# A change to a kernel

A Trainium2 kernel in Tile. Each change is traced through the code before it is run; then its result is given, and at the end why.

## The inputs

From the reference program:

~~~python
D_MODEL = 1024
BATCH = 1
SEQ = 256
DEPTH = 2
GRID_W = 64
CTX_LEN = 256
EPS = 1e-6
NEG_INF = -1e30
CHUNK = 128
SGU_GROUPS = 4
SGU_CH = 128
SGU_WIDTH = SGU_GROUPS * SGU_CH
HEAD_DIM = 64
N_Q_HEADS = 8
N_KV_HEADS = 2
Q_PER_KV = N_Q_HEADS // N_KV_HEADS
ATTN_WIDTH = N_Q_HEADS * HEAD_DIM
KV_WIDTH = N_KV_HEADS * HEAD_DIM
WINDOW = 128
ATTN_BLOCK = 128
ATTN_SCALE = HEAD_DIM ** -0.5
ROPE_BASE = 10000.0
ROPE_FREQS = HEAD_DIM // 4
EVEN_SPLITS = (SGU_WIDTH, 2 * SGU_WIDTH, 2 * SGU_WIDTH + ATTN_WIDTH, 2 * SGU_WIDTH + ATTN_WIDTH + KV_WIDTH)
IN_EVEN = 2 * SGU_WIDTH + ATTN_WIDTH + 2 * KV_WIDTH
MIX_EVEN = SGU_WIDTH + ATTN_WIDTH
D_RNN = 1280
LRU_BLOCKS = 10
LRU_BLOCK = D_RNN // LRU_BLOCKS
CONV_W = 4
CONV_LEFT = 2
LRU_C = 8.0
D_FF = 2816
N_EXPERTS = 8
TOP_K = 2
N_EVEN = (DEPTH + 1) // 2
N_ODD = DEPTH // 2
kernel_name = "hybrid_sgu_swa_rglru_moe_dit_block"
~~~

The reference program's inputs, by name, type and shape:

~~~text
x: float32 [1, 256, 1024]
c: float32 [1, 1024]
ctx: float32 [1, 256, 1024]
c_ctx: float32 [1024]
ada_w_e: float32 [1, 1024, 6144]
ada_b_e: float32 [1, 6144]
norm1_e: float32 [1, 1024]
norm2_e: float32 [1, 1024]
w_in_e: float32 [1, 1024, 1792]
sgu_w: float32 [1, 4, 128, 128]
sgu_b: float32 [1, 4, 128]
attn_sink: float32 [1, 8]
w_out_e: float32 [1, 1024, 1024]
ffn_w1: float32 [1, 1024, 2816]
ffn_w3: float32 [1, 1024, 2816]
ffn_w2: float32 [1, 2816, 1024]
ada_w_o: float32 [1, 1024, 6144]
ada_b_o: float32 [1, 6144]
norm1_o: float32 [1, 1024]
norm2_o: float32 [1, 1024]
w_in_o: float32 [1, 1024, 2560]
conv_w: float32 [1, 4, 1280]
conv_b: float32 [1, 1280]
lru_wa: float32 [1, 2, 10, 128, 128]
lru_ba: float32 [1, 2, 1280]
lru_wx: float32 [1, 2, 10, 128, 128]
lru_bx: float32 [1, 2, 1280]
lru_lambda: float32 [1, 2, 1280]
w_out_o: float32 [1, 1280, 1024]
router_w: float32 [1, 1024, 8]
moe_w1: float32 [1, 8, 1024, 2816]
moe_w3: float32 [1, 8, 1024, 2816]
moe_w2: float32 [1, 8, 2816, 1024]
final_norm: float32 [1024]
~~~

## The kernel

This version passes the check below. Parts that the changes do not touch are left out, as marked.

~~~python
import math
from contextlib import ExitStack
import numpy as np
import concourse.bass as bass
import concourse.tile as tile
from concourse import mybir
from concourse._compat import with_exitstack
from concourse.bass import ds
F32 = mybir.dt.float32
F32R = mybir.dt.float32r
I32 = mybir.dt.int32
U32 = mybir.dt.uint32
AF = mybir.ActivationFunctionType
ALU = mybir.AluOpType
AX = mybir.AxisListType
PSUM = bass.MemoryType.PSUM
P = 128
D = 1024
KT = D // P
NT = 4
EPS = 1e-6
D_FF = 2816
D_RNN = 1280
NB = 10
NE = 8
GRID_W = 64
ROPE_FREQS = 16
SWAP16 = [(i + 16) % 32 for i in range(32)]
C_SEL2 = 0
C_SELB = C_SEL2 + 2
C_LT = C_SELB + 256
C_ONE = C_LT + 128
C_SLOT = C_ONE + 128
C_E8 = C_SLOT + 128
C_TOT = C_E8 + 8
C_MASK = C_TOT
C_COS = C_MASK + 256
C_SIN = C_COS + 256
C_ID = C_SIN + 256
C_ALL = C_ID + 128
def shape_constants():
# ... lines 42 to 56 left out
    for p in range(P):
# ... lines 58 to 60 left out
        c[p, C_COS:C_COS + 256] = np.cos(ang)
        c[p, C_SIN:C_SIN + 256] = np.sin(ang) * (1.0 if half else -1.0)
    c[:, C_SLOT:C_SLOT + 128] = i[None, :]
    c[:, C_E8:C_E8 + 8] = np.arange(8)
    return c
class Stream:
    def __init__(self, nc, units, slots, hslots, tag):
        self.nc, self.units, self.slots, self.hslots, self.tag = nc, units, slots, hslots, tag
        self.halves = [(i, j) for i, u in enumerate(units) if u["cut"] for j in range(2)]
        self.n_dma = self.n_split = self.n_used = self.n_get = self.n_half = self.cur = 0
        self.rt, self.hl, self.freed = {}, {}, set()
        self.behind = None
    def pump_dma(self, n=None):
        while self.n_dma < (n or len(self.units)):
            i = self.n_dma
            pool, before = self.slots(i)
            if pool is None or before is not None and before not in self.freed:
                return
            pool, tag = pool
            t = pool.tile([P, 2048], F32, tag=tag, name=f"raw{self.tag}{i}")
            for dst, src in self.units[i]["parts"](t):
                self.nc.sync.dma_start(dst, src)
            self.rt[i] = t
            self.n_dma += 1
    def pump(self):
        self.pump_dma()
        while self.n_split < len(self.halves):
            i, j = self.halves[self.n_split]
            pool, before = self.hslots(self.n_split)
            if i >= self.n_dma or pool is None or before is not None and before >= self.n_used:
                return
            h, l = [pool.tile([P, 1024], F32R, tag=k, name=f"{k}{self.tag}{i}{j}") for k in ("wh", "wl")]
            for hv, lv, src in self.units[i]["cut"](h, l, self.rt[i], j):
                sp = (self.nc.scalar.copy(hv, src),
                      self.nc.vector.tensor_tensor(lv, src, hv.bitcast(F32), op=ALU.subtract))
                if self.behind:
                    self.behind(*sp)
            self.hl[i, j] = (h, l)
            self.n_split += 1
            if j == 1:
                del self.rt[i]
                self.freed.add(i)
                self.pump_dma()
    def get(self, *keys, n=1, pump=True):
        self.n_used += self.cur
        self.cur = n
        if pump:
            self.pump()
        r = []
        for _ in range(n):
            i = self.n_get
            assert self.units[i]["key"] in keys, (self.units[i]["key"], keys)
            r.append(self.hl.pop((i, self.n_half)))
            self.n_half += 1
            if self.n_half == 2:
                self.n_half, self.n_get = 0, i + 1
        return r if n > 1 else r[0]
    def get_raw(self, key):
        i = self.n_get
        assert self.units[i]["key"] == key, (self.units[i]["key"], key)
        self.n_used += self.cur
        self.cur = 0
        self.n_get += 1
        self.pump()
        return self.rt.pop(i)
    def done_raw(self, pump=True):
        self.freed.add(self.n_get - 1)
        self.pump() if pump else self.pump_dma()
def by_rows(h, l, r, j):
    return [(h, l, r[:, 1024 * j:1024 * j + 1024])]
def by_columns(h, l, r, j):
    src = r.rearrange("p (k f) -> p k f", k=8)[:, :, 128 * j:128 * j + 128]
    return [tuple(t.rearrange("p (k f) -> p k f", k=8) for t in (h, l)) + (src,)]
def kunit(key, w, k0, nk, c0, ncol, cut=by_rows):
    def parts(t):
        dst = t[:, :nk * ncol].rearrange("p (k f) -> p k f", k=nk)
        src = w[k0 * P:(k0 + nk) * P, c0:c0 + ncol].rearrange("(k p) f -> p k f", p=P)
        return [(dst, src)]
    return dict(key=key, parts=parts, cut=cut)
def cunit(key, w, c0):
    return kunit(key, w, 0, 8, c0, 256, by_columns)
def views(hl, nk):
    return tuple(t.rearrange("p (k f) -> p k f", k=nk) for t in hl)
@with_exitstack
def tile_block(ctx, tc, a, out):
    nc = tc.nc
    V, S, T = nc.vector, nc.scalar, nc.tensor
    HALF_FF = D_FF // 256
    GW = [512] * 5 + [256]
    units = []
    we, wo = a["ada_w_e"][0], a["ada_w_o"][0]
    def ada_units(name, w, n):
        for u in range(2):
            units.append(kunit((name, n, u), w, 4 * u, 4, 512 * n, 512, None))
    def q_cut(h, l, r, j):
        src = r.rearrange("p (k a h d) -> p k a h d", k=4, a=2, h=4)[:, 2 * j:2 * j + 2]
        hv, lv = [t.rearrange("p (k h a d) -> p k h a d", k=2, h=4, a=2) for t in (h, l)]
        return [(hv[:, :, :, i], lv[:, :, :, i], src[:, :, i]) for i in range(2)]
    def woe_unit(u):
        w = a["w_out_e"][0]
        def parts(t):
            r = []
            for c in range(2):
                for i in range(2):
                    r0 = 512 + 256 * i + 64 * (2 * u + c)
                    r.append((t[64 * i:64 * i + 64, D * c:D * c + D], w[r0:r0 + 64, :]))
            return r
        return dict(key=("woe", 2 + u), parts=parts, cut=by_rows)
    def lru_unit(b):
        def parts(t):
            r = []
            for d in range(2):
                for j, w in enumerate((a["lru_wa"][0], a["lru_wx"][0])):
                    o = 256 * (2 * d + j)
                    r.append((t[:, o:o + 256].rearrange("p (h f) -> p h f", h=2),
                              w[d, 2 * b:2 * b + 2].rearrange("h p f -> p h f")))
            return r
        return dict(key=("lru", b), parts=parts, cut=None)
    def moe_p_units(e, g, w1, w3):
        r = []
        for nm, w in (("m1", w1), ("m3", w3)):
            if GW[g] == 512:
                r += [kunit((nm, e, g, u), w, 4 * u, 4, 512 * g, 512) for u in range(2)]
            else:
                r.append(kunit((nm, e, g, 0), w, 0, 8, 512 * g, 256))
        return r
    def moe_o_units(e, g, w2):
        return [kunit(("m2", e, g, u), w2, 4 * g + 2 * u, 2, 0, D) for u in range(GW[g] // 256)]
    win, wio = a["w_in_e"][0], a["w_in_o"][0]
    f1, f3, f2 = a["ffn_w1"][0], a["ffn_w3"][0], a["ffn_w2"][0]
    m1, m3, m2 = a["moe_w1"][0], a["moe_w3"][0], a["moe_w2"][0]
    e1_units = [kunit(("v", u), win, 4 * u, 4, 512, 512) for u in range(2)]
    e1_units += [cunit(("u", u), win, 256 * u) for u in range(2)]
# ... lines 194 to 198 left out
    for i, un in enumerate(e1_units):
        units.append(un)
        for n in ((1, 3), (4,), (5,), (6,), (7,), (8,), (9,), ())[i]:
            ada_units("ae", we, n)
    units.append(kunit(("woe", 1), a["w_out_e"][0], 2, 2, 0, D))
    units += [woe_unit(u) for u in range(2)]
    for n in (10, 11):
        ada_units("ae", we, n)
    AO = list(range(12))
    for g in range(HALF_FF + 1):
# ... lines 209 to 211 left out
        if g > 0:
            units.append(kunit(("f2", g - 1), f2, 2 * (g - 1), 2, 0, D))
    ada_units("ao", wo, AO[HALF_FF])
    ODD = [("gate", 0), ("gate", 1), ("rec", 0), ("gate", 2), ("lru", 0), ("rec", 1), ("rec", 2), ("lru", 1), ("gate", 3), ("rec", 3), ("lru", 2), ("rec", 4), ("lru", 3), ("gate", 4), ("lru", 4)]
    for k, b in ODD:
        units.append(lru_unit(b) if k == "lru" else cunit((k, b), wio, (D_RNN if k == "rec" else 0) + 256 * b))
    WHOLE = 3
    units += [kunit(("woo", b), a["w_out_o"][0], 2 * b, 2, 0, D, by_rows if b >= WHOLE else None)
              for b in range(NB // 2)]
    n_dense = len(units)
    steps = [(e, g) for e in range(NE) for g in range(6)]
    for k in range(len(steps) + 1):
        if k < len(steps):
            e, g = steps[k]
            units += moe_p_units(e, g, m1[e], m3[e])
        if k > 0:
            e, g = steps[k - 1]
            units += moe_o_units(e, g, m2[e])
    NRAW, NRAW_B = 4, 6
    NRAW_MOE = NRAW + NRAW_B + 1
    HA, HB = 4, 5
    cp = ctx.enter_context(tc.tile_pool(name="const", bufs=1))
    small = ctx.enter_context(tc.tile_pool(name="small", bufs=2))
    rawp = ctx.enter_context(tc.tile_pool(name="raw", bufs=NRAW))
    hlp = ctx.enter_context(tc.tile_pool(name="hl", bufs=HA))
    pp = ctx.enter_context(tc.tile_pool(name="ps", bufs=1, space=PSUM))
    ctr = [0]
    def nm(s):
        ctr[0] += 1
        return f"{s}_{ctr[0]}"
    def bank(tag, bufs):
        return pp.tile([P, 512], F32, tag=tag, bufs=bufs, name=nm(tag))
    def mm():
        return bank("mm", 4)
    def tr():
        return bank("tr", 2)
    def po():
        return bank("po", 2)
    def bcast_row(row, n):
        return bass.AP(tensor=row.tensor, offset=row.offset, ap=[[0, P], [1, n]])
    def mm3(dst, aH, aL, bH, bL, start, stop):
        T.matmul(dst, aH, bH, start=start, stop=False)
        T.matmul(dst, aH, bL, start=False, stop=False)
        return T.matmul(dst, aL, bH, start=False, stop=stop)
    rawB, hlB = [], []
    def slots(i):
        m = i - n_dense
        if m < 0:
            return (rawp, "raw"), i - NRAW if i >= NRAW else None
        q = m % NRAW_MOE
        before = i - NRAW_MOE if m >= NRAW_MOE else None
        if q < NRAW_B:
            return (rawB[0], "raw") if rawB else None, before
        if q < NRAW_B + NRAW:
            return (rawp, "raw"), before if before is not None else n_dense - NRAW + q - NRAW_B
        return (lp, "xn"), before
    h_dense = 2 * sum(u["cut"] is not None for u in units[:n_dense])
    def hslots(x):
        m = x - h_dense
        if m < HA:
            return hlp, x - HA if x >= HA else None
        return (hlp if m % HB < HA else hlB[0] if hlB else None), (x - HB if m >= HB else None)
    def behind(*last):
        def f(*ins):
            for x, y in zip(ins, last):
                tc.add_manual_dep(x.ins, y.ins.name, mybir.DependencyInfo(mybir.DependencyClass.NoSync,
                                                                          mybir.DependencyReason.DATA))
        return f
    st = Stream(nc, units, slots, hslots, "")
    CT = cp.tile([P, C_TOT], F32, name="CT")
    ident = cp.tile([P, P], F32, name="ident")
    VT = cp.tile([P, 3, P], F32, name="VT")
    AB = cp.tile([P, 2, 2, 2, KT], F32, name="AB")
    Xl = cp.tile([P, 2, D], F32, name="Xl")
    gates = {}
    gates["ao", 5, 0] = cp.tile([P, D], F32, name="gate_o5")
    rwA = cp.tile([P, KT, NE], F32, name="rwA")
    lgB, cnt_p = [cp.tile([P, NE], F32, name=k) for k in ("lgB", "cntp")]
    G, M, M1, M2, pos, lg, mx, mf = [cp.tile([P, 2, NE], F32, name=k)
                                     for k in ("G", "M", "M1", "M2", "pos", "lg", "mxr", "mfr")]
    mi = cp.tile([P, 2, NE], U32, name="mir")
    ovf = cp.tile([P, 3, 2, 3], F32, name="ovf")
    ovi = cp.tile([P, 8], I32, name="ovi")
    sp8, nsp8 = [cp.tile([P, 20], F32, name=f"lam{i}") for i in range(2)]
    e8 = CT[:, C_E8:C_E8 + 8]
    lp = ctx.enter_context(tc.tile_pool(name="long", bufs=1))
    def big(tag, shape, dt):
        return lp.tile(shape, dt, tag=tag, name=nm(tag))
    esA = ctx.enter_context(ExitStack())
    cpA = esA.enter_context(tc.tile_pool(name="constA", bufs=1))
    gates["ao", 2, 0] = cpA.tile([P, D], F32, name="gate_o2")
    rw = cpA.tile([P, KT, NE], F32, name="rw")
    esG = esA.enter_context(ExitStack())
    gpE = esG.enter_context(tc.tile_pool(name="gateE", bufs=1))
    Xc = gpE.tile([P, 2, D], F32, name="Xc")
    act = cpA.tile([P, KT, 32], F32, name="act")
    def xt(t):
        return Xl[:, t, :] if t < 2 else Xc[:, t - 2, :]
    def ada_mm(name, n, pump=True):
        p = po()
        for u in range(2):
            w = st.get_raw((name, n, u)).rearrange("p (k f) -> p k f", k=4)
            for g in range(4):
                T.matmul(p[32 * g:32 * g + 32, :], act[:, 4 * u + g, :], w[:, g, :],
                         start=(u == 0), stop=(u == 1))
            st.done_raw(pump)
        s = gpE.tile([P, 512], F32, tag="adas", bufs=2, name=nm("adas"))
        V.tensor_copy(s, p)
        return s
    def ada_fin(name, n, s, streams=(0, 1)):
        layer = 0 if name == "ae" else 1
        sec, half = n // 2, n % 2
        if sec in (2, 5):
            sl = slice(512 * half, 512 * half + 512)
            for s_ in streams:
                g = gates[name, sec, s_]
                p = tr()
                T.matmul(p, CT[:, C_SELB + 128 * s_:C_SELB + 128 * s_ + 128], s, start=True, stop=True)
                V.tensor_tensor(g[:, sl], p, g[:, sl], op=ALU.add)
            return
        p = tr()
        for j in range(4):
            T.matmul(p[:, 2 * j:2 * j + 2], s[:, 128 * j:128 * j + 128], CT[:, C_SEL2:C_SEL2 + 2],
                     start=True, stop=True)
        which, c0 = sec // 3, 4 * half
        bias = VT[:, layer, 8 * sec + c0:8 * sec + c0 + 4]
        pv = p[:, 0:8].rearrange("p (j s) -> p s j", s=2)
        for s_ in range(2):
            if sec % 3 == 0:
                V.tensor_tensor(AB[:, which, s_, 1, c0:c0 + 4], pv[:, s_], bias, op=ALU.add)
            else:
                t = small.tile([P, 4], F32, tag="adat", name=nm("adat"))
# ... lines 344 to 346 left out
    def gate_init(name, sec, streams, after):
        ab = a["ada_b_e" if name == "ae" else "ada_b_o"]
        for s_ in streams:
            if (name, sec, s_) not in gates:
                gates[name, sec, s_] = gpE.tile([P, D], F32, tag="gate", bufs=4, name=nm("gate"))
            g = gates[name, sec, s_]
            V.tensor_copy(g[:, 0:1], after)
            nc.scalar.dma_start(g, bcast_row(ab[0, sec * D:(sec + 1) * D], D))
    def rstd_of(ss, n, scale, tag):
        v, q, r, t = [small.tile([P, n], F32, tag=tag + c, name=nm(tag + c)) for c in "vqrt"]
        V.tensor_scalar(v, ss, scale, EPS, op0=ALU.mult, op1=ALU.add)
        root = S.activation(q, v, AF.Sqrt)
        V.reciprocal(r, q)
        V.tensor_tensor(t, v, r, op=ALU.mult)
        V.tensor_tensor(t, t, r, op=ALU.mult)
        V.tensor_scalar(t, t, -0.5, 1.5, op0=ALU.mult, op1=ALU.add)
        V.tensor_tensor(r, r, t, op=ALU.mult)
        rstd_of.root = root
        return r
    def stat(t, ss, junk):
        S.activation(junk, xt(t), AF.Square, accum_out=ss[:, t:t + 1])
    def new_ss():
        return small.tile([P, NT], F32, tag="ss", name=nm("ss"))
    def scale_rows(s_, ss, xn):
        r = rstd_of(ss[:, 2 * s_:2 * s_ + 2], 2, 1.0 / D, "nr")
        for i in range(2):
            V.tensor_scalar(xn[:, i, :], xt(2 * s_ + i), r[:, i:i + 1], None, op0=ALU.mult)
    def mod_T(xn, s_, which, c2, t):
        p = tr()
        for j in range(2):
            for i in range(2):
                c = 2 * c2 + j
                T.transpose(p[:, 256 * j + 128 * i:256 * j + 128 * i + 128], xn[:, i, c * P:c * P + P], ident)
        for j in range(2):
            c = 2 * c2 + j
            S.activation(t[:, j], p[:, 256 * j:256 * j + 256], AF.Identity,
                         scale=AB[:, which, s_, 0, c:c + 1], bias=AB[:, which, s_, 1, c:c + 1])
    def ht():
        return lp.tile([P, 512], F32, tag="ht", bufs=2, name=nm("ht"))
    def turn_rows(s_, ss, xn):
        scale_rows(s_, ss, xn)
        for c2 in range(KT // 2):
            p = mm()
            for j in range(2):
                for i in range(2):
                    c = 2 * c2 + j
                    T.transpose(p[:, 256 * j + 128 * i:256 * j + 128 * i + 128], xn[:, i, c * P:c * P + P], ident)
            S.copy(xn[:, :, 256 * c2:256 * c2 + 256].rearrange("p i (j f) -> p j i f", j=2),
                   p.rearrange("p (j i f) -> p j i f", j=2, i=2))
    def mod_turned(which, s_, c2, xn, hH, hL):
        t = ht().rearrange("p (j i f) -> p j i f", j=2, i=2)
        for j in range(2):
            c = 2 * c2 + j
            last = S.activation(t[:, j], xn[:, :, c * P:c * P + P], AF.Identity,
                                scale=AB[:, which, s_, 0, c:c + 1], bias=AB[:, which, s_, 1, c:c + 1])
        cs = slice(256 * s_, 256 * s_ + 256)
        t = t.rearrange("p j i f -> p j (i f)")
        hs = hH[:, 2 * c2:2 * c2 + 2, cs]
        V.tensor_copy(hs, t)
        V.tensor_tensor(hL[:, 2 * c2:2 * c2 + 2, cs], t, hs.bitcast(F32), op=ALU.subtract)
        return last
    def norm_s(which, s_, ss, xn, hH, hL):
        with tc.high_priority():
            scale_rows(s_, ss, xn)
            for c2 in range(KT // 2):
                t = ht().rearrange("p (j f) -> p j f", j=2)
                mod_T(xn, s_, which, c2, t)
                cs = slice(256 * s_, 256 * s_ + 256)
                hs = hH[:, 2 * c2:2 * c2 + 2, cs]
                V.tensor_copy(hs, t)
                V.tensor_tensor(hL[:, 2 * c2:2 * c2 + 2, cs], t, hs.bitcast(F32), op=ALU.subtract)
    def h_tiles():
        return big("hH", [P, KT, 512], F32R), big("hL", [P, KT, 512], F32R)
    def ws_pair(key, hH, hL, evac, n=512, apart=False):
        def prod(w, p, ts):
            wH, wL = views(w, 8)
            for k in range(KT):
                mm3(p[:, ts], wH[:, k, :], wL[:, k, :], hH[:, k, ts], hL[:, k, ts], k == 0, k == KT - 1)
# ... lines 425 to 436 left out
    def resid(name, sec, t, half, p):
        sl = slice(512 * half, 512 * half + 512)
        tmp = cpA.tile([P, 512], F32, tag="rtmp", bufs=2, name=nm("rtmp"))
        V.tensor_tensor(tmp, p, gates[name, sec, t // 2][:, sl], op=ALU.mult)
        return V.tensor_tensor(xt(t)[:, sl], xt(t)[:, sl], tmp, op=ALU.add)
    def router():
        def ab_cols(k):
            return AB[:, 1, 0, k, :, None].to_broadcast([P, KT, NE])
        V.tensor_tensor(rwA, rw, ab_cols(0), op=ALU.mult)
        V.tensor_tensor(rw, rw, ab_cols(1), op=ALU.mult)
        p = po()
        for k in range(KT):
            T.matmul(p[:, :NE], CT[:, C_ONE:C_ONE + 128], rw[:, k, :], start=(k == 0), stop=(k == KT - 1))
        V.tensor_copy(lgB, p[:, :NE])
    with ExitStack():
        rows = cpA.tile([P, 3, P], F32, name="rows")
# ... lines 453 to 462 left out
        def load_rows(r0, l, src):
            nc.scalar.dma_start(rows[r0:r0 + src.shape[0], l, :], src)
        def load_mod(l, b, n1, n2):
            load_rows(0, l, a[b][0].rearrange("(r f) -> r f", f=P))
            load_rows(48, l, a[n1][0].rearrange("(r f) -> r f", f=P))
            load_rows(56, l, a[n2][0].rearrange("(r f) -> r f", f=P))
# ... lines 469 to 477 left out
        def late_rows():
            load_mod(1, "ada_b_o", "norm1_o", "norm2_o")
            nc.scalar.dma_start(rw, a["router_w"][0].rearrange("(k p) e -> p k e", p=P))
            load_rows(0, 2, a["conv_w"][0].rearrange("j (r f) -> (j r) f", f=P))
            load_rows(40, 2, a["conv_b"][0].rearrange("(r f) -> r f", f=P))
            load_rows(50, 2, a["lru_ba"][0].rearrange("d (r f) -> (d r) f", f=P))
            load_rows(70, 2, a["lru_bx"][0].rearrange("d (r f) -> (d r) f", f=P))
            load_rows(90, 2, a["lru_lambda"][0].rearrange("d (r f) -> (d r) f", f=P))
        def turn_late_rows():
# ... lines 487 to 491 left out
            e_, s_, q_ = [small.tile([P, 20], F32, tag=f"lamt{i}", bufs=1, name=f"lamt{i}") for i in range(3)]
# ... lines 493 to 508 left out
        pend = []
        def ada_step(n, pump=True):
            s = ada_mm("ae", n, pump)
            if pend:
                ada_fin(*pend.pop())
            pend.append(("ae", n, s))
        with tc.tile_pool(name="e1", bufs=1) as sp:
            vg = sp.tile([P, NT, 512], F32, name="vg")
            uT = sp.tile([P, 4, 512], F32, name="uT")
            xns = [t.rearrange("p a f -> p (a f)").rearrange("p (i f) -> p i f", i=2) for t in (vg, uT)]
            ss = new_ss()
            def turn(s_):
                for t in range(2 * s_, 2 * s_ + 2):
                    stat(t, ss, xns[s_][:, t % 2, :])
                turn_rows(s_, ss, xns[s_])
# ... lines 524 to 526 left out
            def ada_half(i):
                for n in (i, 2 + i):
                    ada_step(n, i == 1)
                ada_fin(*pend.pop())
            def prod_v(u, w, ts):
                wH, wL = views(w, 2)
                for t in ts:
                    tk = slice(P * t, P * t + P)
                    for k in range(2):
                        mm3(pv[t], hH[:, 2 * u + k, tk], hL[:, 2 * u + k, tk], wH[:, k, :], wL[:, k, :],
                            u == 0 and k == 0, u == 3 and k == 1)
            def mods(s_, *cs):
                for c2 in cs:
                    mod_turned(0, s_, c2, xns[s_], hH, hL)
# ... lines 541 to 561 left out
            CE = sp.tile([P, C_ID - C_TOT], F32, name="CE")
            nc.scalar.dma_start(CE, a["shape_consts"][:, C_TOT:C_ID])
            cos, sin = CE[:, C_COS - C_TOT:C_COS - C_TOT + 256], CE[:, C_SIN - C_TOT:C_SIN - C_TOT + 256]
            sw = sp.tile([P, 4, P], F32, name="sw")
            nc.scalar.dma_start(sw, a["sgu_w"][0].rearrange("g p q -> p g q"))
            sb = sp.tile([P, 4, P], F32, name="sb")
            nc.scalar.dma_start(sb.rearrange("p g q -> p (g q)"), bcast_row(a["sgu_b"][0], 512))
            sk = sp.tile([P, 8], F32, name="sk")
            nc.scalar.dma_start(sk, bcast_row(a["attn_sink"][0], 8))
            nsk = sp.tile([P, 8], F32, name="nsk")
# ... lines 572 to 577 left out
                def ev(j, p, u=u):
                    S.activation(uT[:, 2 * u + j, :], p, AF.Gelu_apprx_tanh)
                ws_pair(("u", u), hH, hL, ev)
                ada_step(5 + u)
            mv = sp.tile([P, 16, 2], F32, name="mv")
            for t in range(NT):
                for g in range(4):
                    bs = small.tile([P, 6], F32, tag="bs", name=nm("bs"))
# ... lines 586 to 593 left out
            def rope(dst, p):
                sh = sp.tile([P, 256], F32, tag="rsh", bufs=2, name=nm("rsh"))
                V.stream_shuffle(sh, p[:, 0:256], SWAP16)
                V.tensor_tensor(dst[:, 0:256], p[:, 0:256], cos, op=ALU.mult)
                V.tensor_tensor(sh, sh, sin, op=ALU.mult)
                V.tensor_tensor(dst[:, 0:256], dst[:, 0:256], sh, op=ALU.add)
                S.copy(dst[:, 256:512], p[:, 256:512])
            kT = sp.tile([P, 512], F32, name="kT")
            vT = sp.tile([P, 512], F32, tag="pt", bufs=5, name="vT")
            def ev(j, p):
                if j == 0:
                    rope(kT, p)
                else:
                    S.copy(vT, p)
# ... lines 608 to 624 left out
            vv = sp.tile([P, NT, P], F32, name="vv")
# ... lines 626 to 629 left out
            swT = sp.tile([P, 4, P], F32, name="swT")
# ... lines 631 to 637 left out
            def sgu(g):
                p = po()
                for t in range(NT):
                    T.matmul(p[:, P * t:P * t + P], vg[:, t, P * g:P * g + P], swT[:, g, :], start=True, stop=True)
                m = ht().rearrange("p (t f) -> p t f", t=NT)
                V.tensor_tensor(m, p.rearrange("p (t f) -> p t f", t=NT),
                                sb[:, g, None, :].to_broadcast([P, NT, P]), op=ALU.add)
                mf = m.rearrange("p t f -> p (t f)")
                V.tensor_tensor(mf, mf, uT[:, g, :], op=ALU.mult)
                V.tensor_copy(xH[:, g, :], mf)
                V.tensor_tensor(xL[:, g, :], mf, xH[:, g, :].bitcast(F32), op=ALU.subtract)
            combos = [(c, i, t) for c in range(4) for i in range(2) for t in range(NT)]
            sc_t, pr_t, pt_t, ob = {}, {}, {}, {}
            def scores(j):
                c, i, t = combos[j]
                rw = slice(64 * i, 64 * i + 64)
                k0 = 0 if t < 2 else 256
                n = 512 - k0
                p = mm()
                T.matmul(p[:, :n], qT[rw, c, P * t:P * t + P], kT[rw, k0:512], start=True, stop=(t >= 2))
                if t < 2:
                    off = P - P * t
                    T.matmul(p[:, off:off + P], ident, CE[:, P * t:P * t + P],
                             start=False, stop=True)
                sc_t[j] = p
            def soft(j):
# ... lines 664 to 667 left out
                mx = small.tile([P, 4], F32, tag="mx", bufs=4, name=nm("mx"))
                V.tensor_reduce(mx[:, 0:1], p[:, :n], axis=AX.X, op=ALU.max)
                V.tensor_scalar(mx[:, 1:2], mx[:, 0:1], -0.125, nsk[:, h:h + 1], op0=ALU.mult, op1=ALU.min)
                pr = sp.tile([P, 512], F32, tag="pt", bufs=5, name=nm("pr"))
# ... lines 672 to 677 left out
            def ptrans(j):
                nb = 4 if combos[j][2] < 2 else 2
                pr = pr_t.pop(j)
                p = tr()
                for b in range(nb):
                    T.transpose(p[:, P * b:P * b + P], pr[:, P * b:P * b + P], ident)
                pt = sp.tile([P, 512], F32, tag="pt", bufs=5, name=nm("pt"))
                S.copy(pt[:, :P * nb], p[:, :P * nb])
                pt_t[j] = pt
# ... lines 687 to 700 left out
            NCB = len(combos)
# ... lines 702 to 713 left out
            def woe(k, t, h, w):
                tk, cs = slice(P * t, P * t + P), slice(512 * h, 512 * h + 512)
                mm3(accs[t, h], xH[:, k, tk], xL[:, k, tk], w[0][:, cs], w[1][:, cs], k == 0, k == KT - 1)
# ... lines 717 to 736 left out
        with tc.tile_pool(name="ffn", bufs=1) as sp:
            acc = sp.tile([P, NT, D], F32, name="facc")
            gs = {}
            def ffn_p(g):
                gH = sp.tile([P, 2, 512], F32R, tag="gH", bufs=2, name=nm("gH"))
                gL = sp.tile([P, 2, 512], F32R, tag="gL", bufs=2, name=nm("gL"))
                gs[g] = gH, gL
                s1 = {}
                def ev1(j, p):
                    s1[j] = sp.tile([P, 512], F32, tag="s1", bufs=3, name=nm("s1"))
                    S.activation(s1[j], p, AF.Silu)
                def ev3(j, p):
                    V.tensor_tensor(s1[j], s1[j], p, op=ALU.mult)
                    S.copy(gH[:, j, :], s1[j])
                    V.tensor_tensor(gL[:, j, :], s1[j], gH[:, j, :].bitcast(F32), op=ALU.subtract)
# ... lines 752 to 797 left out
        with tc.tile_pool(name="odd", bufs=1) as sp:
            gT = sp.tile([P, NB, 256], F32, name="gT")
            hs = sp.tile([P, NB, 256], F32, name="hs")
            def col(i):
                return VT[:, 2, i:i + 1]
            def gate(b):
                def ev_gate(j, p):
                    if b < 3:
                        S.activation(gT[:, 2 * b + j, :], p[:, :256], AF.Gelu_apprx_tanh)
                    else:
                        S.copy(gT[:, 2 * b + j, :], p[:, :256])
                ws_pair(("gate", b), hH, hL, ev_gate, n=256)
            tfs = {}
            def rec(b):
                def ev_rec(j, p):
                    blk = 2 * b + j
                    pv = p.rearrange("p (s f) -> p s f", s=2)
                    tf = sp.tile([P, 2, 256], F32, tag="tf", bufs=4, name=nm("tf"))
                    S.activation(tf, pv, AF.Identity, scale=col(20 + blk), bias=col(40 + blk))
                    for i, o in ((0, -2), (1, -1), (3, 1)):
                        lo, hi = max(0, -o), 256 - max(0, o)
                        V.scalar_tensor_tensor(tf[:, :, lo:hi], pv[:, :, lo + o:hi + o], col(10 * i + blk),
                                               tf[:, :, lo:hi], op0=ALU.mult, op1=ALU.add)
                    tfs[b, j] = tf.rearrange("p s f -> p (s f)")
                ws_pair(("rec", b), hH, hL, ev_rec)
            parts = {}
            def c20(t, b, j, d):
                i = 10 * d + 2 * b + j
                return t[:, i:i + 1]
            def halves(k):
                return [sp.tile([P, 2, 512], F32, tag="rz", bufs=10, name=nm(k)) for _ in range(2)]
            def lru_gates(b):
                w = st.get_raw(("lru", b))[:, :1024].rearrange("p (d w h f) -> p d w h f", d=2, w=2, h=2)
                if b % 2 == 0:
                    t = big("xn", [P, 4, 512], F32)
                    R = [t[:, 0:2], t[:, 2:4]]
                else:
                    R = halves("R")
                I = halves("I")
# ... lines 837 to 846 left out
                Z = halves("Z")
# ... lines 848 to 852 left out
            def lru_decay(b):
                R, I, Z = parts[b]
                for j in range(2):
                    for d in range(2):
                        A_ = R[j][:, d, :]
                        last = S.activation(A_, A_, AF.Exp, scale=c20(nsp8, b, j, d))
                    for d in range(2):
                        sq = ht()
                        V.tensor_tensor(sq, R[j][:, d], R[j][:, d], op=ALU.mult)
                        V.scalar_tensor_tensor(Z[j][:, d], sq, 1.0, Z[j][:, d], op0=ALU.add, op1=ALU.mult)
                return last
            def lru_scan(b):
                R, I, Z = parts.pop(b)
# ... lines 866 to 878 left out
            def in_turn(f, b):
                with ExitStack() as es:
                    if tail[0] is not None:
                        es.enter_context(tc.issue_after(tail[0].ins))
                    tail[0] = f(b)
            def lru(b):
                lru_gates(b)
                lru_decay(b)
                lru_scan(b)
# ... lines 888 to 928 left out
            with tc.issue_after(last_g.ins):
                S.activation(small.tile([P, 1], F32, tag="warm", name="warm"), CT[:, C_ONE:C_ONE + 1], AF.Sqrt)
            rr, sqs = {}, {}
            for t in range(2):
                sqs[t] = sq = small.tile([P, 2], F32, tag="sq", name=nm("sq"))
# ... lines 934 to 957 left out
        hlB.append(ctx.enter_context(tc.tile_pool(name="hlB", bufs=HB - HA)))
        moe = ctx.enter_context(tc.tile_pool(name="moe", bufs=1))
        rawB.append(ctx.enter_context(tc.tile_pool(name="rawB", bufs=NRAW_B)))
# ... lines 961 to 963 left out
        LL = big("hL", [P, 4096], F32R)
# ... lines 965 to 967 left out
        def put_disp(d, pr, i):
            for j in range(2):
                e = 2 * pr + j
                r = V.tensor_scalar(d[:, i, P * j:P * j + P], slot, pos[:, i, e:e + 1], M[:, i, e:e + 1],
                                    op0=ALU.is_equal, op1=ALU.mult)
            return r
        def make_disp(pr):
            dsp[pr] = d = moe.tile([P, 2, 256], F32R, tag="disp", bufs=2, name=nm("disp"))
            for i in range(2):
                put_disp(d, pr, i)
        def route_rest():
            d = moe.tile([P, 4, 2], F32, name="dr")
            V.tensor_tensor(d[:, 0], mx[:, :, 1], mx[:, :, 0], op=ALU.subtract)
            S.activation(d[:, 1], d[:, 0], AF.Exp)
            V.tensor_scalar(d[:, 2], d[:, 1], 1.0, None, op0=ALU.add)
# ... lines 983 to 992 left out
            ov, rk, hit, jk = [moe.tile([P, NE], F32, name=k) for k in ("ov", "rk", "hit", "jk")]
# ... lines 994 to 997 left out
            cnt = moe.tile([P, 8], F32, name="cnt")
# ... lines 999 to 1009 left out
        def gather(dst_key, dsp, n):
            tH = moe.tile([P, KT, 256], F32R, tag="xTH", name=nm("xTH"))
            tL = LL[:, 0:2048].rearrange("p (k f) -> p k f", k=KT)
            done = []
            for c2 in range(KT // 2):
                p = tr() if dst_key or c2 < 2 else po()
                for j in range(2):
                    cs = slice(P * (2 * c2 + j), P * (2 * c2 + j) + P)
                    for i in range(2):
                        T.matmul(p[:, 256 * j:256 * j + n], h2H[:, i, cs], dsp(i), start=(i == 0), stop=False)
                        T.matmul(p[:, 256 * j:256 * j + n], h2L[:, i, cs], dsp(i), start=False, stop=(i == 1))
                js = slice(2 * c2, 2 * c2 + 2)
                tm = ht().rearrange("p (j f) -> p j f", j=2)[:, :, :n]
                for j in range(2):
                    c = 2 * c2 + j
                    x = S.activation(tm[:, j], p[:, 256 * j:256 * j + n], AF.Identity,
                                     scale=AB[:, 1, 0, 0, c:c + 1], bias=AB[:, 1, 0, 1, c:c + 1])
                if dst_key == 0:
                    V.tensor_copy(tH[:, js, :n], tm)
                else:
                    S.copy(tH[:, js, :n], tm)
                y = V.tensor_tensor(tL[:, js, :n], tm, tH[:, js, :n].bitcast(F32), op=ALU.subtract)
                done.append((x, y))
            xT[dst_key] = tH, tL
            return done
        def turn_disp(dsp):
            dst = moe.tile([P, 256], F32R, tag="dispT", bufs=3, name=nm("dispT"))
            p = tr()
            for i in range(2):
                T.transpose(p[:, P * i:P * i + P], dsp(i).bitcast(F32), ident)
            S.copy(dst, p[:, :256])
            return dst
        def moe_p(s_, e, g, x, c0):
            xh, xl = x
            w = GW[g]
            p1, p3 = mm(), mm()
            nk = 1024 // w
            for name, p in (("m1", p1), ("m3", p3)):
                for u in range(8 // nk):
                    wH, wL = views(s_.get((name, e, g, u // 2)), nk)
                    for k in range(nk):
                        kk = nk * u + k
                        mm3(p[:, :w], xh[:, kk, c0:c0 + P], xl[:, kk, c0:c0 + P], wH[:, k, :], wL[:, k, :],
                            kk == 0, kk == 7)
            s1 = ht()
            S.activation(s1[:, :w], p1[:, :w], AF.Silu)
            V.tensor_tensor(s1[:, :w], s1[:, :w], p3[:, :w], op=ALU.mult)
            return s1
        def moe_t(key, g, s1):
            w = GW[g]
            p = tr()
            for j in range(w // P):
                T.transpose(p[:, P * j:P * j + P], s1[:, P * j:P * j + P], ident)
            gH = moe.tile([P, 512], F32R, tag="mgH", bufs=2, name=nm("mgH"))
            gL = moe.tile([P, 512], F32R, tag="mgL", bufs=2, name=nm("mgL"))
            S.copy(gH[:, :w], p[:, :w])
            V.tensor_tensor(gL[:, :w], p[:, :w], gH[:, :w].bitcast(F32), op=ALU.subtract)
            gTs[key] = gH, gL
        def moe_o(s_, e, g, key):
            if g == 0:
                yo[e] = po(), po()
            gH, gL = gTs.pop(key)
            for k in range(GW[g] // P):
                wH, wL = s_.get(("m2", e, g, k // 2))
                js = slice(P * k, P * k + P)
                for h in range(2):
                    cs = slice(512 * h, 512 * h + 512)
                    last = mm3(yo[e][h], gH[:, js], gL[:, js], wH[:, cs], wL[:, cs],
                               g == 0 and k == 0, g == 5 and k == 1)
            return last
        def moe_y(e):
            yh, yl = [LL[:, 2048 + D * i:2048 + D * i + D].rearrange("p (h f) -> p h f", h=2) for i in range(2)]
            for h in range(2):
                y = ht()
                V.tensor_tensor(y, yo[e][h], gates["ao", 5, 0][:, 512 * h:512 * h + 512], op=ALU.mult)
                S.copy(yh[:, h], y)
                V.tensor_tensor(yl[:, h], y, yh[:, h].bitcast(F32), op=ALU.subtract)
            yHL[e] = yh, yl
        def combine(e, dT, gate):
            yh, yl = yHL.pop(e)
            for i in range(2):
                for h in range(2):
                    p = tr()
                    T.matmul(p, dT[:, P * i:P * i + P], yh[:, h], start=True, stop=False)
                    T.matmul(p, dT[:, P * i:P * i + P], yl[:, h], start=False, stop=True)
                    dst = Xl[:, i, 512 * h:512 * h + 512]
                    V.scalar_tensor_tensor(dst, p, gate(i), dst, op0=ALU.mult, op1=ALU.add)
        def gather_pair(pr):
            d = dsp.pop(pr)
            done = gather(2 * pr, lambda i: d[:, i, :], 256)
            xT[2 * pr + 1] = xT[2 * pr]
            for j in range(2):
                dTs[2 * pr + j] = turn_disp(lambda i: d[:, i, P * j:P * j + P])
            return done
        d0 = moe.tile([P, 2, 256], F32R, tag="disp", bufs=2, name="disp0")
        dsp[0] = d0
        last = last_m
        for t in range(2):
            with tc.issue_after(rstd_of.root.ins):
                last_h = S.activation(h2H[:, t], Xl[:, t, :], AF.Copy, scale=rr[t])
            p = po()
            if t == 1:
                T.matmul(p[:, 0:NE], one, M[:, 0, :], start=True, stop=False)
            T.matmul(p[:, 0:NE], lt, M[:, t, :], start=(t == 0), stop=True)
            with tc.issue_after(last.ins):
                V.tensor_copy(pos[:, t, :], p[:, 0:NE])
                last = put_disp(d0, 0, t)
            with tc.issue_after(last.ins):
                last_l = last = V.scalar_tensor_tensor(h2L[:, t], Xl[:, t, :], rr[t], h2H[:, t].bitcast(F32),
                                              op0=ALU.mult, op1=ALU.subtract)
        st.behind = behind(last_h, last_l)
        st.pump()
        done = gather_pair(0)
        hi.close()
        st.behind = behind(*done[1])
        st.pump()
        with tc.issue_after(done[-1][1].ins):
            route_rest()
            make_disp(1)
        for k in range(len(steps) + 2):
            if k < len(steps):
                e, g = steps[k]
                s1 = moe_p(st, e, g, xT[e], P * (e % 2))
                st.behind = None
                if e % 2 == 1 and g == 5 and e + 1 < NE:
                    gather_pair(e // 2 + 1)
                    if e // 2 + 2 < NE // 2:
                        make_disp(e // 2 + 2)
            if k >= 2 and steps[k - 2][1] == 5:
                ee = steps[k - 2][0]
                combine(ee, dTs.pop(ee), lambda i, ee=ee: G[:, i, ee:ee + 1])
            if 1 <= k <= len(steps):
                last_t = moe_o(st, *steps[k - 1], steps[k - 1])
                if steps[k - 1][1] == 5:
                    moe_y(steps[k - 1][0])
            if k < len(steps):
                with tc.issue_after(last_t.ins):
                    moe_t(steps[k], g, s1)
    def overflow(j):
        if j == 3:
            return
        n = nc.values_load(ovi[0:1, j:j + 1], min_val=0, max_val=1)
        with tc.If(n > 0):
            e = nc.sync.value_load(ovi[0:1, 4 + j:5 + j], min_val=0, max_val=NE - 1)
            key = ("o", j)
            w1, w3, w2 = [w[ds(e, 1)].rearrange("o p f -> (o p) f") for w in (m1, m3, m2)]
            un = []
            for g in range(6):
                un += moe_p_units(key, g, w1, w3) + moe_o_units(key, g, w2)
            so = Stream(nc, un, lambda i: ((rawp, "raw"), i - NRAW if i >= NRAW else None),
                        lambda i: (hlp, i - HA if i >= HA else None), f"o{j}")
            with ExitStack():
                pj = small.tile([P, 2], F32, tag="pj", name=nm("pj"))
                V.tensor_scalar(pj, ovf[:, j, :, 0], -float(P), None, op0=ALU.add)
                d = moe.tile([P, 2, 256], F32R, tag="disp", bufs=2, name=nm("disp"))
                for i in range(2):
                    V.tensor_scalar(d[:, i, 0:P], slot, pj[:, i:i + 1], ovf[:, j, i, 1:2],
                                    op0=ALU.is_equal, op1=ALU.mult)
                gather(key, lambda i: d[:, i, 0:P], P)
                dT = turn_disp(lambda i: d[:, i, 0:P])
                for g in range(6):
                    s1 = moe_p(so, key, g, xT[key], 0)
                    moe_t((key, g), g, s1)
                    moe_o(so, key, g, (key, g))
                moe_y(key)
                combine(key, dT, lambda i: ovf[:, j, i, 2:3])
            overflow(j + 1)
    overflow(0)
    with ExitStack():
        fn = moe.tile([P, D], F32, tag="xTH", name="fn")
        nc.sync.dma_start(fn, bcast_row(a["final_norm"], D))
        for t in range(2):
            sq = small.tile([P, 2], F32, tag="sq", name=nm("sq"))
            for h in range(2):
                S.activation(ht(), Xl[:, t, 512 * h:512 * h + 512], AF.Square, accum_out=sq[:, h:h + 1])
            V.tensor_tensor(sq[:, 0:1], sq[:, 0:1], sq[:, 1:2], op=ALU.add)
            r = rstd_of(sq[:, 0:1], 1, 1.0 / D, "n1")
# ... lines 1187 to 1190 left out
_INS = ["x", "c", "ctx", "c_ctx", "ada_w_e", "ada_b_e", "norm1_e", "norm2_e", "w_in_e", "sgu_w", "sgu_b",
# ... lines 1192 to 1194 left out
def kernel(**inputs):
    import concourse.bacc as _bacc
    from concourse.bass_utils import run_bass_kernel_spmd as _run
    nc = _bacc.Bacc("TRN2", target_bir_lowering=False, num_devices=1)
    arrays, args = {}, {}
    feed = {name: np.ascontiguousarray(inputs[name]) for name in _INS}
    feed["shape_consts"] = shape_constants()
    for name, v in feed.items():
        arrays[f"in_{name}_dram"] = v
        args[name] = nc.dram_tensor(f"in_{name}_dram", v.shape, mybir.dt.from_np(v.dtype), kind="ExternalInput").ap()
    out = nc.dram_tensor("out_0_dram", (1, 256, D), F32, kind="ExternalOutput").ap()
    with tile.TileContext(nc) as tc:
        tile_block(tc, args, out)
    r = _run(nc, [arrays], core_ids=[0])
    return r.results[0]["out_0_dram"]
~~~

## The check

Each version is built for the chip and then run in the instruction-level simulator with its race detector on. The run must end, and the outputs must be finite and agree with the reference within bounds. A version can fail by a data race, a semaphore race, a deadlock, NaN or inf, wrong values, a read of memory that it has not written, or a refusal by the build. The simulator fills memory that was never written with NaN and refuses most reads of bytes that still belong to an earlier tile. Tile gives a tile its slot at its first write; tiles of one tag take their slots in the order in which the code first writes them, while other ready work may be reordered; a deadlock over slots is found when the kernel is built. The race detector takes semaphore waits and drains, with what follows from them, as order. Queue order serves between TensorE's matmuls and transposes, except in the row-tile case below; on another engine it does not order a compute instruction's write after an earlier compute instruction's read, whatever the distance. It also counts as data races, when nothing orders them, two engines on one PSUM bank and 32-partition quadrant, reads included; two matmuls from different row tiles of one tiling mode into one bank and quadrant; and two Pool instructions in which different Q7 cores both read or both write the same 16 partitions, the cores being counted from each operand's start partition. A wait on an engine's compute instruction covers its earlier compute instructions. Most reads of SBUF or PSUM bytes last written under another tensor's name are refused, padding included.

## Change 1, to the kernel above

~~~diff
--- before.py
+++ after.py
@@ -70,6 +70,17 @@
         self.n_dma = self.n_split = self.n_used = self.n_get = self.n_half = self.cur = 0
         self.rt, self.hl, self.freed = {}, {}, set()
         self.behind = None
+        self.todo, self.last = [], None
+    def later(self, n, f):
+        self.todo.append([n, f])
+    def run_todo(self, tc, all_=False):
+        for x in self.todo:
+            x[0] -= 1
+        now = [f for n, f in self.todo if n <= 0 or all_]
+        self.todo = [] if all_ else [x for x in self.todo if x[0] > 0]
+        for f in now:
+            with tc.issue_after(self.last[0].ins), tc.issue_after(self.last[1].ins):
+                f()
     def pump_dma(self, n=None):
         while self.n_dma < (n or len(self.units)):
             i = self.n_dma
@@ -93,6 +104,7 @@
             for hv, lv, src in self.units[i]["cut"](h, l, self.rt[i], j):
                 sp = (self.nc.scalar.copy(hv, src),
                       self.nc.vector.tensor_tensor(lv, src, hv.bitcast(F32), op=ALU.subtract))
+                self.last = sp
                 if self.behind:
                     self.behind(*sp)
             self.hl[i, j] = (h, l)
@@ -106,6 +118,8 @@
         self.cur = n
         if pump:
             self.pump()
+        if self.todo:
+            self.run_todo(self.tc)
         r = []
         for _ in range(n):
             i = self.n_get
@@ -278,6 +292,7 @@
                                                                           mybir.DependencyReason.DATA))
         return f
     st = Stream(nc, units, slots, hslots, "")
+    st.tc = tc
     CT = cp.tile([P, C_TOT], F32, name="CT")
     ident = cp.tile([P, P], F32, name="ident")
     VT = cp.tile([P, 3, P], F32, name="VT")
@@ -1044,6 +1059,7 @@
             w = GW[g]
             p1, p3 = mm(), mm()
             nk = 1024 // w
+            s1 = ht()
             for name, p in (("m1", p1), ("m3", p3)):
                 for u in range(8 // nk):
                     wH, wL = views(s_.get((name, e, g, u // 2)), nk)
@@ -1051,19 +1067,22 @@
                         kk = nk * u + k
                         mm3(p[:, :w], xh[:, kk, c0:c0 + P], xl[:, kk, c0:c0 + P], wH[:, k, :], wL[:, k, :],
                             kk == 0, kk == 7)
-            s1 = ht()
-            S.activation(s1[:, :w], p1[:, :w], AF.Silu)
-            V.tensor_tensor(s1[:, :w], s1[:, :w], p3[:, :w], op=ALU.mult)
+                if name == "m1":
+                    s_.later(1, lambda: S.activation(s1[:, :w], p1[:, :w], AF.Silu))
+                else:
+                    s_.later(1, lambda: V.tensor_tensor(s1[:, :w], s1[:, :w], p3[:, :w], op=ALU.mult))
             return s1
-        def moe_t(key, g, s1):
+        def moe_t(s_, key, g, s1):
             w = GW[g]
             p = tr()
             for j in range(w // P):
                 T.transpose(p[:, P * j:P * j + P], s1[:, P * j:P * j + P], ident)
             gH = moe.tile([P, 512], F32R, tag="mgH", bufs=2, name=nm("mgH"))
             gL = moe.tile([P, 512], F32R, tag="mgL", bufs=2, name=nm("mgL"))
-            S.copy(gH[:, :w], p[:, :w])
-            V.tensor_tensor(gL[:, :w], p[:, :w], gH[:, :w].bitcast(F32), op=ALU.subtract)
+            def evac():
+                S.copy(gH[:, :w], p[:, :w])
+                V.tensor_tensor(gL[:, :w], p[:, :w], gH[:, :w].bitcast(F32), op=ALU.subtract)
+            s_.later(2, evac)
             gTs[key] = gH, gL
         def moe_o(s_, e, g, key):
             if g == 0:
@@ -1144,7 +1163,7 @@
                     moe_y(steps[k - 1][0])
             if k < len(steps):
                 with tc.issue_after(last_t.ins):
-                    moe_t(steps[k], g, s1)
+                    moe_t(st, steps[k], g, s1)
     def overflow(j):
         if j == 3:
             return
@@ -1158,6 +1177,7 @@
                 un += moe_p_units(key, g, w1, w3) + moe_o_units(key, g, w2)
             so = Stream(nc, un, lambda i: ((rawp, "raw"), i - NRAW if i >= NRAW else None),
                         lambda i: (hlp, i - HA if i >= HA else None), f"o{j}")
+            so.tc = tc
             with ExitStack():
                 pj = small.tile([P, 2], F32, tag="pj", name=nm("pj"))
                 V.tensor_scalar(pj, ovf[:, j, :, 0], -float(P), None, op0=ALU.add)
@@ -1169,7 +1189,9 @@
                 dT = turn_disp(lambda i: d[:, i, 0:P])
                 for g in range(6):
                     s1 = moe_p(so, key, g, xT[key], 0)
-                    moe_t((key, g), g, s1)
+                    so.run_todo(tc, True)
+                    moe_t(so, (key, g), g, s1)
+                    so.run_todo(tc, True)
                     moe_o(so, key, g, (key, g))
                 moe_y(key)
                 combine(key, dT, lambda i: ovf[:, j, i, 2:3])
~~~

### Trace

1. Diff, hunk by hunk.
- `Stream.__init__`: adds `todo` and `last`. `later(n, f)` queues a closure. `run_todo` lowers every count, then runs the closures at 0 (or all of them) under two `issue_after` blocks.
- `pump`: `self.last = sp`, the ScalarE copy and VectorE subtract of the newest split.
- `get`: after the pump, `run_todo(self.tc)` whenever `todo` is not empty.
- `st.tc = tc`; `so.tc = tc`.
- `moe_p`: `s1 = ht()` moves up (tag "ht", 2 bufs). The Silu and the product with `p3` (tag "mm", 4 banks) become `later(1, ...)`.
- `moe_t`: gains `s_`. The `S.copy` into `gH` and the subtract into `gL` (tags "mgH", "mgL", 2 bufs each, reading one "tr" bank) become `later(2, evac)`.
- Main call passes `st`. The overflow loop flushes with `run_todo(tc, True)` after `moe_p` and after `moe_t`.

2. Gets per call. With w = 512, nk = 2, so `range(8 // nk)` gives 4 gets for m1 and 4 for m3. With w = 256 (g = 5), nk = 4: 2 and 2. `moe_o` makes `GW[g] // P` gets: 4, or 2 for g = 5. Each call to `get` lowers each pending count by one before it returns.

3. Silu. It is queued with count 1 after the m1 matmuls. The first m3 get runs it, before any m3 matmul is written. The closure reads `p1`, `s1`, `w`, which are locals of this `moe_p` call and are not rebound later. The p1 matmuls are already emitted, so Tile records the read after write. This place closes.

4. Are closure bindings wrong elsewhere? `evac` captures `p`, `gH`, `gL`, `w` of its own `moe_t` call, and `j` is not used in it. The product captures `p3` directly; the loop variable `p` is not used in either lambda. Closed by the names themselves.

5. Is the product emitted before the transposes, on a middle trip? At k = 1, `moe_p` queues it with count 1. Then `moe_o(st, *steps[0], ...)` calls `s_.get(("m2", 0, 0, 0))`, and the product is emitted there. `moe_t` follows with `T.transpose(p..., s1...)`, so the order holds. For g = 5 with odd e and `e + 1 < NE`, `gather_pair` comes between `moe_p` and `moe_o` but makes no get and does not read s1. The same `moe_o` get emits the product.

6. The first trip, k = 0. `moe_p(st, 0, 0, ...)` leaves the product pending. Then `e % 2 == 1` is false, `k >= 2` is false, and `1 <= k` is false. The next call is `moe_t(st, steps[0], g, s1)`, with no get between. Its four transposes are emitted while s1 holds only the Silu of p1. Tile tracks dependencies in emission order, so the product, emitted at k = 1's first get, becomes a write after those reads. `evac` then copies transposed silu(p1) without the factor p3: 512 of 2816 hidden columns of expert 0 are wrong, yet finite. This is a certain fault of values for the tokens routed to expert 0. (The `last_t` used at k = 0 is set in lines left out.)

7. Evacuation on a middle trip. `moe_t` at k queues count 2. At k + 1, the first `moe_p` get takes it to 1 and the second to 0; even g = 5 makes 4 gets. `moe_o` for that step comes after `moe_p`, so gH and gL are written before `gH[:, js]` is read. At k = 1 the queue holds product (1) and evac (2), which run at gets one and two. These trips are sound.

8. The last trips. `len(steps)` is 48. At k = 47 (e = 7, g = 5), `moe_p` queues the product, `moe_o` for step 46 (g = 4) makes 4 gets and emits it, and `moe_t` queues evac with count 2. At k = 48, `if k < len(steps)` is false, so there is no `moe_p`. `steps[46][1]` is 4, so there is no combine. `moe_o(st, *steps[47], ...)` starts: `gTs.pop(key)` hands out gH and gL, and k' = 0 calls `s_.get(("m2", 7, 5, 0))`. The count goes from 2 to 1 and nothing runs. Then `mm3(yo[e][h], gH[:, js], gL[:, js], ...)` is emitted for h = 0 and 1, that is six matmuls reading columns 0 to 127 of tiles with no write behind them.

9. Could another line write those two tiles earlier? gH and gL are fresh `moe.tile` objects, and the only writer is `evac`. It is emitted at k' = 1's get, after the six matmuls. Tile gives a slot at the first write, so at the read these tiles have none of their own; the two slots of "mgH" belonged to earlier steps' tiles. Nothing printed flushes the queue between `moe_t` at k = 47 and that read. The suspicion stands: the read comes before the write on every schedule.

10. Other waits. `run_todo` orders work behind `self.last`. A split is emitted only when `before >= self.n_used` is false, so it waits on matmuls already emitted, and no cycle appears. The "ht" tag holds s1 in one slot while gather's `tm` tiles rotate through the other. The two "tr" banks: a `moe_t` bank is evacuated by the second get of the next `moe_p`, before gather or combine asks for one. No deadlock is seen.

11. Operand legality: the moved Silu, product, copy and subtract keep their engines. The subtract has one PSUM input (`p`), within the limit of one PSUM tensor input per VectorE instruction that the Trainium skill states in its PSUM page. Space is unchanged.

12. Overflow: the flush after `moe_p` emits the product before `moe_t`, and the flush after `moe_t` emits evac before `moe_o`. `so.last` is set by the first pump. This path closes.

13. Weighing. There are two certain faults. Step 6 gives finite wrong values, visible only in the final comparison. Steps 8 and 9 have TensorE reading gH and gL of the last step before anything has written them, which the build or the simulator meets before outputs are compared. The forecast is a read of never-written memory, with wrong values behind it.

Verdict before the run: it reads memory that it has not written, or goes out of bounds (chance of passing: 2 in 100).

### Result

The version read memory that it had not written, or went out of bounds.

~~~text
RuntimeError: Attempt to read data for sbuf tensor mgH_1137_13389 (id: 2266) accessed memory that's potentially conflicting with
  - mgH_1125_13147 (line 1080, id: 2224)
~~~

## Trying a fix

Steps 8 and 9 found it: the unwritten tile is `mgH_1137_13389` (id 2266); `mgH_1125_13147` (id 2224, line 1080) still owns the bytes, twelve names or two steps earlier, matching two bufs. A repair must flush `evac` before the last `moe_o`, and step 6's product before the first `moe_t`.

~~~diff
--- before.py
+++ after.py
@@ -1163,6 +1163,9 @@
                     moe_y(steps[k - 1][0])
             if k < len(steps):
+                st.run_todo(tc, True)
                 with tc.issue_after(last_t.ins):
                     moe_t(st, steps[k], g, s1)
+                if k + 1 == len(steps):
+                    st.run_todo(tc, True)
     def overflow(j):
         if j == 3:
~~~

The flush before `moe_t` emits the pending product at k = 0 and finds an empty queue on later trips. The flush at k = 47 writes gH and gL before the last `moe_o` reads them. Both run behind a split emitted earlier, so no cycle is expected, and no tile is added. Middle trips keep the delayed work. The remaining risk is a scheduling stall or a fault in left-out lines that the first error hid. Chance of passing: 90 in 100.

The patched version passed the check.

The run confirms that the version with both flushes passes; the patched version was not run on a chip. The patch cures the fault: `evac` is now emitted before the last `moe_o`. It gives up the deferral of the first trip's product and of the last step's evacuation, and keeps the other deferrals of the main loop. Neither flush was tested alone, so the first one's need rests on step 6. A flush before the last `moe_o` is not the only possible repair: `evac` has only to be emitted before the first matmul that reads its tiles, and a count of 1 would put it at that `moe_o`'s first get (not run).

## Why change 1 failed

The rule comes from the check: most reads of bytes that still belong to an earlier tile are refused, and a tile gets its slot only at its first write. Before the change, the copy and subtract stood inside `moe_t`, ahead of every `moe_o` that read their tiles. Step 6 has its own rule: a read emitted before a write gets the value from before that write. A chip would be harmed too: by the emission order, the first six matmuls of the last `moe_o` would use an earlier step's data for expert 7 (not run).

The trace in hindsight. The verdict was right, and steps 8 and 9 decided it. Step 13's "a read of never-written memory" is false as to the bytes: the message names them as conflicting with an earlier tile. Step 10's "by the second get of the next `moe_p`" is false for the last step, which has no next `moe_p`: its bank would be evacuated at the second get of the last `moe_o`, still before the last `combine`. The result settles that the read is refused. It does not show step 6's second fault, the missing `p3` factor on the first trip, which was not run alone. The patched version does not have that one: its flush before `moe_t` emits the product at k = 0. Step 6 noted that `last_t` is first set in left-out lines, and its finding does not rest on that.

To carry over. When a change defers a tile's writes until a number of later calls, count those calls on the first and last trips of a software-pipelined loop, where a stage that normally supplies them is skipped, and compare with the first read.
